# A change to a kernel

A Trainium2 kernel in raw Bass. Each change is traced through the code before it is run; then its result is given, and at the end why.

## The inputs

From the reference program:

~~~python
D_MODEL = 1024
BATCH = 1
SEQ = 256
DEPTH = 2
N_MIXERS = 2
N_META = 16
GRID_W = 64
NA_KH = 8
NA_KW = 16
NA_HEADS = 16
NA_HEAD_DIM = D_MODEL // NA_HEADS
DA_HEADS = 8
DA_HEAD_DIM = D_MODEL // (2 * DA_HEADS)
T5_BUCKETS = 32
T5_MAX_DIST = 128
Q_BLOCK = 128
D_FF = int(math.ceil(8 * D_MODEL / 3 / 128)) * 128
FFN_RES = 0.5
RMS_EPS = 1e-6
N_A_LAYERS = (DEPTH + 1) // 2
N_B_LAYERS = DEPTH // 2
DEPTH_2 = 1
MIX_WIDTH = D_MODEL
ATT_HEADS = 8
ATT_HEAD_DIM = 64
ATT_W = ATT_HEADS * ATT_HEAD_DIM
ROPE_DIM = ATT_HEAD_DIM // 4
ROPE_THETA = 500000.0
MOBA_BLOCK = 256
MOBA_TOPK = 3
Q_BLOCK_2 = 64
MLSTM_HEADS = 4
MLSTM_QK_DIM = 64
MLSTM_V_DIM = 128
ML_QK_W = MLSTM_HEADS * MLSTM_QK_DIM
ML_V_W = MLSTM_HEADS * MLSTM_V_DIM
MLSTM_CHUNK = 64
D_FF_2 = 4 * D_MODEL
EPS = 1e-6
IN_SPLITS = (ATT_W, ATT_W, ATT_W, ML_QK_W, ML_QK_W, ML_V_W, ML_V_W, MLSTM_HEADS, MLSTM_HEADS)
IN_WIDTH = 3 * ATT_W + 2 * ML_QK_W + 2 * ML_V_W + 2 * MLSTM_HEADS
_drawn_inputs = setup_inputs
def setup_inputs(seed=0):
    out = dict(first_inputs(seed))
    for name, value in second_inputs(seed + 1).items():
        if name != "x":
            out[name + "_2"] = value
    return out
def setup_inputs(seed=0):
    import zlib
    import numpy as np
    out = dict(_drawn_inputs(seed))
    spreads = {}
    factors = {'da_subln_g': 3.53,
     'g_mix_pre_2': 3.539,
     'b_igate_2': 64.0,
     'g_mlstm_out_2': 74.02,
     'g_mix_post_2': 16.738,
     'g_mlp_pre_2': 54.027,
     'g_mlp_post_2': 80.216}
    for name, (base, spread) in spreads.items():
        noise = np.random.default_rng([zlib.crc32(name.encode()), seed]).standard_normal(out[name].shape)
        drawn = base * np.exp(spread * noise) if base else spread * noise
        out[name] = __import__('jax').numpy.asarray(drawn.astype(out[name].dtype))
    for name, factor in factors.items():
        out[name] = (out[name] * factor).astype(out[name].dtype)
    return out
~~~

## The kernel

This version passes the check below. Parts that the changes do not touch are left out, as marked.

~~~python
import math
from contextlib import ExitStack
import numpy as np
import concourse.bass as bass
from concourse import mybir
ALU = mybir.AluOpType
ACT = mybir.ActivationFunctionType
AX_X = mybir.AxisListType.X
F32 = mybir.dt.float32
F32R = mybir.dt.float32r
I32 = mybir.dt.int32
P = 128
D = 1024
DC = D // P
NX = 256
NM = 16
NT = NX + NM
# ... lines 18 to 46 left out
NA, DA, MIX, MLP = 1, 4, 6, 7
# ... lines 48 to 52 left out
def phases():
    shapes = []
    for k in range(8):
        if k in (NA, DA, MIX):
            shapes += [(12, 12), (4, 4)]
        elif k == MLP:
# ... lines 59 to 68 left out
def parts_of(phase_index):
    k, second = divmod(phase_index, 2)
    if second and k == MLP:
# ... lines 72 to 84 left out
def program(nc, A, out):
    with ExitStack() as ctx:
        def sem(name):
            return ctx.enter_context(nc.semaphore(name))
# ... lines 89 to 98 left out
        h = sb("h", [P, DC, NT])
        x_hi = sb("x_hi", [P, DC, NT], F32R)
        x_lo_at = cursor[0]
        x_lo = sb("x_lo", [P, DC, NT], F32R)
        y_at = cursor[0]
        y = sb("y", [P, DC, NT])
# ... lines 105 to 110 left out
        scaled = sb("scaled", [P, 4, NT])
        gains = sb("gains", [P, G_COLS])
        ident = sb("ident", [P, P])
# ... lines 114 to 140 left out
        cosined = sb("cosined", [P, DC, NX], F32, c)
        c = [region]
        out_rows = sb("out_rows", [P, 2, D], F32, c)
# ... lines 144 to 178 left out
        tail = sb("tail", [P, DC, 8], F32, c)
        tail_hi = sb("tail_hi", [P, DC, 36], F32R, c)
        tail_lo = sb("tail_lo", [P, DC, 36], F32R, c)
# ... lines 182 to 192 left out
        gate = [sb(f"gate{n}", [4, NX], F32, c) for n in range(11)]
        assert c[0] <= bias_at, (c[0], bias_at)
        acc = ctx.enter_context(nc.psum_tensor("acc", [P, 2, 2, 512], F32))
        aux = ctx.enter_context(nc.psum_tensor("aux", [P, 4, 512], F32))
        acc_flat = acc[:, :, :, :].rearrange("p a b n -> p (a b) n")
        ps_sum = aux[:, 3, :]
        reach = 2 * NT - 1 - NM
        line_dram = nc.dram_tensor("line_dram", (8, P, reach), F32).ap()
        band_dram = nc.dram_tensor("band_dram", (112, GRID_W, 127), F32).ap()
        raw_full = [sem(f"raw_full{i}") for i in range(SLOTS)]
        w_hi_ready = sem("w_hi_ready")
        w_lo_ready = sem("w_lo_ready")
        panel_used = sem("panel_used")
        acc_free = sem("acc_free")
        x_hi_ready = sem("x_hi_ready")
        x_ready = sem("x_ready")
        h_ready = sem("h_ready")
        sq_ready = sem("sq_ready")
        sq_added = sem("sq_added")
        sum_ready = sem("sum_ready")
        sd_ready = sem("sd_ready")
        rstd_ready = sem("rstd_ready")
        scaled_ready = sem("scaled_ready")
        silu_ready = sem("silu_ready")
        hidf_ready = sem("hidf_ready")
        hid_hi_ready = sem("hid_hi_ready")
        hid_ready = sem("hid_ready")
        in_full = sem("in_full")
        tab_full = sem("tab_full")
        const_ready = sem("const_ready")
        rpb_full = sem("rpb_full")
        band_full = sem("band_full")
        bias_full = sem("bias_full")
        masked = sem("masked")
        x_turned = sem("x_turned")
        gains_turned = sem("gains_turned")
        gains_ready = sem("gains_ready")
        line_ready = sem("line_ready")
        line_copied = sem("line_copied")
        line_full = sem("line_full")
        da_bias_full = sem("da_bias_full")
        lam_full = sem("lam_full")
        lam_step = sem("lam_step")
        lam_exp = sem("lam_exp")
        mix_full = sem("mix_full")
        gate_full = sem("gate_full")
        table_loaded = sem("table_loaded")
        out_turned = sem("out_turned")
        out_copied = sem("out_copied")
        out_full = sem("out_full")
        mixers = {}
        for k, tag in ((NA, "na"), (DA, "da"), (MIX, "mix")):
            mixers[k] = {n: sem(f"{tag}_{n}") for n in (
                "proj", "v_turned", "vm_turned", "v_copied", "v_copied_act", "vm_copied", "scores", "logits", "probs", "turned",
                "turned_copied", "turned_rest", "pv", "evicted", "o_step", "o_turned", "sq", "sd", "hi")}
        meta_scores = sem("meta_scores")
        meta_step = sem("meta_step")
        meta_exp = sem("meta_exp")
        meta_turn = sem("meta_turn")
        meta_copied = sem("meta_copied")
        meta_pv = sem("meta_pv")
        tail_step = sem("tail_step")
        tail_hi_ready = sem("tail_hi_ready")
        rope_step = sem("rope_step")
        rope_sin = sem("rope_sin")
        rope_mm = sem("rope_mm")
# ... lines 259 to 278 left out
        def source(phase_index, i, j):
# ... lines 280 to 287 left out
            if k == MLP:
# ... lines 289 to 296 left out
        def attention_units(k):
# ... lines 298 to 305 left out
            elif k == DA:
# ... lines 307 to 325 left out
        def wait(eng, s, value):
            if isinstance(value, int) and value <= 0:
                return
            eng.wait_ge(s, value)
        block = ctx.enter_context(nc.Block())
        @block.sync
        def _(sp):
            def load(phase_index, i, j):
# ... lines 334 to 337 left out
                wait(sp, w_lo_ready, p - 3)
                sp.dma_start(raw[:, slot, 0:nk * CW].rearrange("p (k n) -> p k n", n=CW),
                             source(phase_index, i, j)).then_inc(raw_full[slot], 16)
            sp.dma_start(ident[:, :], A["ident"]).then_inc(in_full, 16)
            sp.dma_start(gain_rows[:, :], A["norm_g"].rearrange("l j (c p) -> (l j c) p", p=P)).then_inc(in_full, 16)
            sp.dma_start(gain_rows2[:, :], A["vectors"]).then_inc(in_full, 16)
            sp.dma_start(x_rows[:, :, :], A["x"][0].rearrange("(t p) d -> p t d", p=P)).then_inc(in_full, 16)
            sp.dma_start(meta_rows[:, :], A["meta_tokens"]).then_inc(in_full, 16)
            def rpb_rows_in(quarter):
                for hd in range(4 * quarter, 4 * quarter + 4):
                    sp.dma_start(bands[7 * hd:7 * hd + 7, 48:79], A["na_rpb"][0, hd, 4:11, :]).then_inc(rpb_full, 16)
            def tables_out(quarter):
                if quarter == 0:
                    sp.wait_ge(rpb_full, 16 * 16)
                    sp.wait_ge(line_copied, 2)
                r, l = slice(28 * quarter, 28 * quarter + 28), slice(2 * quarter, 2 * quarter + 2)
                sp.dma_start(band_dram[r], bands[r, :].unsqueeze(1).broadcast_to([28, GRID_W, 127])).then_inc(band_full, 16)
                sp.dma_start(line_dram[l], line[l, :].unsqueeze(1).broadcast_to([2, P, reach])).then_inc(line_full, 16)
            def diagonals_in(hd):
                row = GRID_W * 127
                for r in range(GRID_H):
                    t, part = divmod(r, 2)
                    sp.dma_start(
# ... lines 361 to 363 left out
            def da_bias_in(hd):
                for t in range(2):
                    base = hd * P * reach - P * t
                    sp.dma_start(da_bias[:, hd, t, 0:NX],
                                 bass.AP(line_dram.tensor, base + NT - 1, [[reach - 1, P], [1, NX]]))\
                        .then_inc(da_bias_full, 16)
                    sp.dma_start(da_bias[:, hd, t, NX:NT],
                                 bass.AP(line_dram.tensor, base + NX - 1, [[reach - 1, P], [1, NM]]))\
                        .then_inc(da_bias_full, 16)
            def between(n, panel):
                if n == 1:
                    if panel == 0:
                        sp.wait_ge(band_full, 16 * 4)
                        for t in range(2):
                            sp.dma_start(na_bias[:, :, t, NX:NT], A["na_meta_bias"][0].partition_broadcast(P))\
                                .then_inc(bias_full, 16)
                    diagonals_in(panel)
                if n == 5:
                    if panel == 0:
                        sp.wait_ge(line_full, 16 * 4)
                        sp.wait_ge(h_ready, DC * (NA + 2))
                    if panel < 8:
                        da_bias_in(panel)
                if n == 11 and panel == 0:
                    sp.wait_ge(h_ready, DC * (DA + 2))
                    for dst, src in ((causal[:, :], A["causal"]), (causal_t[:, :], A["causal_t"]),
# ... lines 390 to 392 left out
                        sp.dma_start(dst, src).then_inc(mix_full, 16)
            for n, ph in enumerate(PHASES):
                bodies = ph.panels // 4
                first = 0
                if n == 0:
                    for j in range(8):
                        load(n, j // 4, j % 4)
                        if j == 4:
                            sp.wait_ge(const_ready, 1)
# ... lines 402 to 404 left out
                        for j in range(4):
                            load(n, i, j)
                            if j % 2 and i > 2:
                                tables_out(2 * (i - 3) + j // 2)
                    first = 5
                if n in (1, 5, 11):
                    for panel in range(ph.panels):
                        load(n, panel // 4, panel % 4)
                        between(n, panel)
                elif bodies - first > 1:
                    with sp.Fori(first, bodies) as i:
                        for j in range(4):
                            load(n, i, j)
                elif bodies > first:
                    for j in range(4):
                        load(n, first, j)
                for j in range(ph.panels % 4):
                    load(n, bodies, j)
            for t in range(2):
                sp.wait_ge(out_copied, 2 * (t + 1))
                sp.dma_start(out[0, P * t:P * t + P, :], out_rows[:, t, :]).then_inc(out_full, 16)
            sp.wait_ge(out_full, 32)
        @block.tensor
        def _(pe):
            def product(o, wh, wl, xh, xl, first, last):
                nc.tensor.matmul(o, wh, xh, start=first, stop=False)
                nc.tensor.matmul(o, wh, xl, start=False, stop=False)
                return nc.tensor.matmul(o, wl, xh, start=False, stop=last)
            def panel(n, i, j, a, pair, chunks, first, last, rhs_hi, rhs_lo, wait_rhs, halfway=None):
                p = i * 4 + (PHASES[n].p0 + j)
                slot = (PHASES[n].p0 + j) % 2
                pe.wait_ge(w_lo_ready, p + 1)
                if first:
                    wait(pe, acc_free, a - 1)
                for q, k in enumerate(chunks):
                    if q == 4 and halfway is not None:
                        halfway()
                    wait_rhs(k)
                    for m in range(2):
                        w = slice(q * CW + m * P, q * CW + m * P + P)
# ... lines 445 to 448 left out
            def from_x(n, split, tokens, sum_event, before_panel=None):
# ... lines 450 to 466 left out
                elif bodies > 1:
# ... lines 468 to 486 left out
            def sum_most(event, tokens):
                pe.wait_ge(sq_added, additions(event + 1))
                wait(pe, sd_ready, event)
# ... lines 490 to 503 left out
            def turn_values(k, b):
# ... lines 505 to 511 left out
                for c in (2 * b, 2 * b + 1):
# ... lines 513 to 521 left out
                    for t in range(2):
                        tr = nc.tensor.transpose(aux[:, b, NX * (c % 2) + P * t:NX * (c % 2) + P * t + P],
                                                 proj[:, src, P * t:P * t + P], ident[:, :])
                tr.then_inc(s["v_turned"], 1)
                if b == 3 and k != MIX:
                    pe.wait_ge(s["v_copied"], 2)
                    for c, src in enumerate(V_SRC[k]):
                        tr = nc.tensor.transpose(aux[0:NM, c // 4, P * (c % 4):P * (c % 4) + P],
                                                 proj[:, src, NX:NT], ident[:, :])
                    tr.then_inc(s["vm_turned"], 1)
            def attention(k, between=None):
# ... lines 533 to 535 left out
                for step in range(n + 2):
# ... lines 537 to 549 left out
                    if step < n:
                        u = step
                        q, kk, w, bias, v0, vw, nb, rest, o = units[u]
                        wait(pe, s["logits"], u - 1)
# ... lines 554 to 556 left out
                    if 1 <= step <= n:
# ... lines 558 to 560 left out
                        wait(pe, s["turned_copied"], u - 1)
                        if rest:
                            wait(pe, s["turned_rest"], u - 1)
                        bank = aux[:, 2 + u % 2, :]
                        for b in range(nb):
                            tr = nc.tensor.transpose(bank[:, P * b:P * b + P], probs[:, u % 2, P * b:P * b + P], ident[:, :])
                        if rest:
                            tr = nc.tensor.transpose(bank[0:NM, 2 * P:3 * P], probs[:, u % 2, NX:NT], ident[:, :])
                        tr.then_inc(s["turned"], 1)
# ... lines 570 to 584 left out
            def turn_heads(k, meta):
# ... lines 586 to 589 left out
                for c in range(8):
# ... lines 591 to 600 left out
                    wait(pe, x_ready, base + c - 3 if c >= 4 else 0)
                    for t in range(2):
                        tr = nc.tensor.transpose(aux[:, c % 4, P * t:P * t + P], o_rows[:, t, P * c:P * c + P], ident[:, :])
                    if meta:
                        tr = nc.tensor.transpose(aux[:, c % 4, NX:NT], o_meta[:, P * c:P * c + P], ident[0:NM, 0:NM])
                    tr.then_inc(s["o_turned"], 1)
            pe.wait_ge(in_full, 16 * 5)
            nc.tensor.transpose(ps_sum[:, 0:96], gain_rows[:, :], ident[0:96, 0:96])
            nc.tensor.transpose(ps_sum[:, 96:G_COLS], gain_rows2[:, :], ident[0:G_COLS - 96, 0:G_COLS - 96])\
                .then_inc(gains_turned, 1)
            for c in range(DC):
                wait(pe, h_ready, c - 2)
                bank = aux[:, c % 3, :]
                for t in range(2):
                    nc.tensor.transpose(bank[:, P * t:P * t + P], x_rows[:, t, P * c:P * c + P], ident[:, :])
                nc.tensor.transpose(bank[:, NX:NT], meta_rows[:, P * c:P * c + P], ident[0:NM, 0:NM])\
                    .then_inc(x_turned, 1)
            pe.wait_ge(tab_full, 32)
            pe.wait_ge(h_ready, DC)
# ... lines 620 to 624 left out
            def gates():
                pe.wait_ge(tail_step, 1)
                for c in range(DC):
                    mm = product(aux[0:36, 2, 0:NX], tail_hi[:, c, :], tail_lo[:, c, :],
                                 x_hi[:, c, 0:NX], x_lo[:, c, 0:NX], c == 0, c == DC - 1)
# ... lines 630 to 642 left out
                    rotate_chunk(4 + m, acc_flat[:, 3, :])
                if step in (4, 8, 12):
                    pe.wait_ge(rope_done, step // 2 + 2)
            ffns = [0, 2, 3, 5]
            for k in range(8):
                _, _, _, tokens, tokens_out = SUBS[k]
                from_x(2 * k, SPLIT_IN[k], tokens, 2 * k,
                       (lambda j: turn_values(k, j)) if k in (NA, DA, MIX) else None)
                if k == NA:
                    s = mixers[NA]
                    def meta_part(step):
                        if step == 3:
                            for hd in range(16):
                                q = slice(64 * (hd % 2), 64 * (hd % 2) + 64)
                                mm = nc.tensor.matmul(
                                    acc_flat[0:NM, 1 + 2 * (hd % 2), NM * (hd // 2):NM * (hd // 2) + NM],
                                    proj[q, hd // 2, NX:NT], proj[q, 8 + hd // 2, NX:NT], start=True, stop=True)
                            mm.then_inc(meta_scores, 1)
                        if step == 12:
                            pe.wait_ge(meta_step, 5)
                            for hd in range(16):
# ... lines 664 to 678 stand in the diff
                if k == DA:
                    attention(k)
                    turn_heads(k, False)
                if k == MIX:
                    s = mixers[k]
                    pe.wait_ge(s["v_copied"], 2)
                    keep_warm(aux[:, 0, :], 8)
                    pe.wait_ge(acc_free, PHASES[2 * k].a0 + 12)
                    pe.wait_ge(gate_step, 11)
                    pe.wait_ge(gate_act, 3)
                    cols = acc_flat[:, 3, :]
                    for t in range(2):
                        nc.tensor.transpose(cols[:, 4 * t:4 * t + 4], gate[6][:, P * t:P * t + P], ident[0:4, 0:4])
                        tr = nc.tensor.transpose(cols[:, 8 + 4 * t:12 + 4 * t], gate[10][:, P * t:P * t + P], ident[0:4, 0:4])
                    tr.then_inc(cols_turned, 1)
                    pe.wait_ge(s["v_copied_act"], 2)
                    for step in range(5):
                        if step < 4:
                            hd = step
                            wait(pe, ml_w, hd - 1)
# ... lines 699 to 715 left out
                            nc.tensor.matmul(o[:, 0:P + 1], wt[:, hd % 2, 0:P], v_ml[:, 0, hd, 0:P + 1],
                                             start=True, stop=True)
                            nc.tensor.matmul(o[:, NX:NX + P + 1], wt[:, hd % 2, P:NX], v_ml[:, 0, hd, 0:P + 1],
                                             start=True, stop=False)
                            nc.tensor.matmul(o[:, NX:NX + P + 1], wt[:, hd % 2, NX:3 * P], v_ml[:, 1, hd, 0:P + 1],
                                             start=False, stop=True).then_inc(ml_pv, 1)
                    attention(k, rope_part)
                    turn_heads(k, False)
                if k in (NA, DA, MIX):
                    from_x(2 * k + 1, SPLIT_HEADS[k], tokens_out, 2 * k + 1)
                elif k == MLP:
                    down(2 * k + 1, 4 * FC // 2, mlp_hi[:, :, :], mlp_lo[:, :, :], MLP_PARTS, 2, tokens_out)
                else:
                    down(2 * k + 1, ffns.index(k) * FC // 2, hid_hi[:, :, 0:tokens], hid_lo[:, :, 0:tokens], FFN_PARTS, 2, tokens_out)
                sum_rest(2 * k + 1, tokens_out)
                if k < 7:
                    keep_warm(aux[:, 0, :], 18)
            pe.wait_ge(h_ready, 9 * DC)
            for t in range(2):
                for b in range(2):
                    for c in range(4):
                        tr = nc.tensor.transpose(aux[:, 2 * t + b, P * c:P * c + P],
                                                 h[:, 4 * b + c, P * t:P * t + P], ident[:, :])
                    tr.then_inc(out_turned, 1)
        @block.scalar
        def _(act):
            def split_ahead(n, i, j):
                ph = PHASES[n]
                local = i * 4 + j if isinstance(i, int) else 4 + j
                nk = chunks_ahead(n, local)
                if nk is None:
                    return
                p = i * 4 + (ph.p0 + j)
                slot = (ph.p0 + j + 2) % SLOTS
                first = n % 2 == 0 and isinstance(i, int) and i == 0 and j == 0
                if first:
                    load_table(ACT.Sqrt)
                act.wait_ge(raw_full[slot], (i + ((ph.p0 + j + 2) // 4 + 1)) * 16)
                act.wait_ge(panel_used, p + 1)
                nc.scalar.activation(w_hi[:, (ph.p0 + j) % 2, 0:nk * CW], raw[:, slot, 0:nk * CW], ACT.Copy)\
                    .then_inc(w_hi_ready, 1)
                if first:
                    deviation(n, SUBS[n // 2][3])
                    if n // 2 not in (NA, DA, MIX, MLP):
                        load_table(ACT.Silu)
            def square(event, pair, src, tokens, bias=None):
                if pair == 0:
                    wait(act, sum_ready, event)
# ... lines 764 to 774 left out
            def load_table(func):
                wait(act, table_loaded, loads[0])
                nc.scalar.activation(warm[:, 1:2], warm[:, 0:1], func).then_inc(table_loaded, 1)
                loads[0] += 1
            def deviation(event, tokens):
                act.wait_ge(sum_ready, event + 1)
                wait(act, rstd_ready, event)
                nc.scalar.activation(sd[:, 0:tokens], ps_sum[:, 0:tokens], ACT.Sqrt, bias=eps[:, 0:1],
                                     scale=1.0 / D).then_inc(sd_ready, 1)
            def split_in(k, behind=None):
                g0, _, _, tokens, _ = SUBS[k]
                for c in range(DC):
                    act.wait_ge(h_ready, DC * k + c + 1)
                    nc.scalar.activation(x_hi[:, c, 0:tokens], h[:, c, 0:tokens], ACT.Copy,
# ... lines 789 to 824 left out
            def attention(k, between=None):
# ... lines 826 to 828 left out
                for u in range(n + 1):
                    if between is not None:
                        between(u)
                    if u < n:
                        w = units[u][2]
                        act.wait_ge(s["logits"], u + 1)
                        wait(act, s["turned"], u - 1)
# ... lines 836 to 838 left out
                    if u >= 1 and units[u - 1][7]:
                        v = u - 1
                        act.wait_ge(s["turned_copied"], v + 1)
                        wait(act, s["pv"], v - 1)
                        nc.scalar.activation(turned[0:NM, v % 2, 2 * P:3 * P], aux[0:NM, 2 + v % 2, 2 * P:3 * P],
                                             ACT.Copy).then_inc(s["turned_rest"], 1)
# ... lines 845 to 849 left out
            def head_squares(idx):
# ... lines 851 to 853 left out
                wait(act, s["sq"], idx - 7)
# ... lines 855 to 857 left out
            def values(k, b):
# ... lines 859 to 864 left out
                nc.scalar.activation(dst, src, ACT.Copy).then_inc(s["v_copied_act"], 1)
                if b == 3 and k != MIX:
                    act.wait_ge(s["vm_turned"], 1)
                    nc.scalar.activation(v_meta[:, :].rearrange("p (a n) -> p a n", a=2), aux[0:NM, 0:2, :],
                                         ACT.Copy).then_inc(s["vm_copied"], 1)
# ... lines 870 to 892 left out
            def first_high(p):
                act.wait_ge(raw_full[p], 16)
                nc.scalar.activation(w_hi[:, p, :], raw[:, p, :], ACT.Copy).then_inc(w_hi_ready, 1)
# ... lines 896 to 899 left out
            for k in range(8):
# ... lines 901 to 903 left out
                if k in (NA, DA, MIX):
# ... lines 905 to 924 left out
                    if k == NA:
# ... lines 926 to 931 left out
                        for c in range(8):
                            act.wait_ge(s["o_turned"], c + 1)
                            nc.scalar.activation(x_hi[:, c, :], aux[:, c % 4, 0:NT], ACT.Copy).then_inc(x_hi_ready, 1)
                        act.wait_ge(lam_step, 2)
                        nc.scalar.activation(lam[:, 2:4], lam[:, 0:2], ACT.Exp).then_inc(lam_exp, 1)
                    if k == DA:
# ... lines 938 to 942 left out
                        for c in range(8):
                            act.wait_ge(s["o_turned"], c + 1)
                            nc.scalar.activation(x_hi[:, c, 0:NX], aux[:, c % 4, 0:NX], ACT.Copy,
                                                 scale=gains[:, G_SUBLN:G_SUBLN + 1]).then_inc(x_hi_ready, 1)
                    if k == MIX:
                        for hd in range(4):
                            act.wait_ge(ml_logw, hd + 1)
                            act.wait_ge(cols_copied, 2)
                            wait(act, ml_w, hd - 1)
# ... lines 952 to 960 left out
                        for c in range(8):
# ... lines 962 to 967 left out
                            nc.scalar.activation(x_hi[:, c, 0:NX], src, ACT.Copy).then_inc(x_hi_ready, 1)
                    if k == DA:
                        split_ahead(n, 2, 3)
                elif k == MLP:
                    def step(i, j):
# ... lines 973 to 975 left out
                        nc.scalar.activation(mlp_hi[:, bass.ds(i * 8 + 2 * j, 2), :], z[:, j % 2, 1, :, 0:NX], ACT.Copy)\
                            .then_inc(hid_hi_ready, 1)
                    bodies(n, step)
                else:
                    before = ffns.index(k) * FC // 2
                    def step(i, j):
                        split_ahead(n, i, j)
                        a, u, unit = i * 4 + (ph.a0 + j), j // 2, i * 2 + (before + j // 2)
                        if j % 2 == 0:
                            act.wait_ge(acc_free, a + 1)
                            nc.scalar.activation(z[:, u, 0, :, 0:tokens], z[:, u, 0, :, 0:tokens], ACT.Silu)\
                                .then_inc(silu_ready, 1)
                        else:
                            act.wait_ge(hidf_ready, unit + 1)
                            nc.scalar.activation(hid_hi[:, bass.ds(i * 4 + (j // 2) * 2, 2), 0:tokens],
                                                 z[:, u, 1, :, 0:tokens], ACT.Copy).then_inc(hid_hi_ready, 1)
                    bodies(n, step)
                output_steps(n + 1, k)
                if k < 7:
                    split_in(k + 1)
            for g in range(4):
                act.wait_ge(out_turned, g + 1)
                nc.scalar.activation(out_rows[:, g // 2, 512 * (g % 2):512 * (g % 2) + 512], aux[:, g, :], ACT.Copy)\
                    .then_inc(out_copied, 1)
        @block.vector
        def _(dve):
            def split_ahead(n, i, j):
                ph = PHASES[n]
                local = i * 4 + j if isinstance(i, int) else 4 + j
                nk = chunks_ahead(n, local)
                if nk is None:
                    return
                p = i * 4 + (ph.p0 + j)
                slot, part = (ph.p0 + j + 2) % SLOTS, (ph.p0 + j) % 2
                dve.wait_ge(panel_used, p + 1)
                dve.wait_ge(w_hi_ready, p + 3)
                nc.vector.tensor_tensor(w_lo[:, part, 0:nk * CW], raw[:, slot, 0:nk * CW],
                                        w_hi[:, part, 0:nk * CW].bitcast(F32), ALU.subtract).then_inc(w_lo_ready, 1)
            def reciprocal(event, tokens):
                dve.wait_ge(sd_ready, event + 1)
                nc.vector.reciprocal(rstd[:, event % 2, 0:tokens], sd[:, 0:tokens]).then_inc(rstd_ready, 1)
                dve.wait_ge(rstd_ready, event + 1)
            def low_part(k, c):
                g0, _, _, tokens, _ = SUBS[k]
                dve.wait_ge(x_hi_ready, 8 * SPLIT_IN[k] + c + 1)
                nc.vector.scalar_tensor_tensor(
                    out=x_lo[:, c, 0:tokens], in0=h[:, c, 0:tokens], scalar=gains[:, g0 + c:g0 + c + 1],
                    in1=x_hi[:, c, 0:tokens].bitcast(F32), op0=ALU.mult, op1=ALU.subtract).then_inc(x_ready, 1)
            def residual(k):
                _, g1, _, _, tokens = SUBS[k]
                dve.wait_ge(acc_free, PHASES[2 * k + 1].a0 + 4)
                reciprocal(2 * k + 1, tokens)
                for c in range(DC + 3):
                    if c < DC:
                        wait(dve, h_ready, DC * (k + 1) + c - 3 if c >= 4 else 0)
                        nc.vector.scalar_tensor_tensor(
                            out=scaled[:, c % 4, 0:tokens], in0=y[:, c, 0:tokens],
                            scalar=gains[:, g1 + c:g1 + c + 1], in1=rstd[:, 1, 0:tokens],
                            op0=ALU.mult, op1=ALU.mult).then_inc(scaled_ready, 1)
                    if c >= 3 and k < 7:
                        low_part(k + 1, c - 3)
                last = PHASES[2 * k + 1].panels - 1
                split_ahead(2 * k + 1, last // 4, last % 4)
            def first_step(i, j):
                return isinstance(i, int) and i == 0 and j == 0
            def sum_first(n, i, j, tokens):
                if first_step(i, j):
                    split_ahead(n, i, j)
                    reciprocal(n, tokens)
            def spread(event, tokens, count=2):
                return rstd[:, event % 2, 0:tokens].unsqueeze(1).broadcast_to([P, count, tokens])
            def evacuate(n, a, pair, tokens, dst, p, factor=None):
                dve.wait_ge(panel_used, p + 1)
                src = acc[:, pair, :, 0:tokens]
                if factor is None:
                    ins = nc.vector.tensor_tensor(dst, src, spread(0, tokens), ALU.mult)
                else:
                    ins = nc.vector.scalar_tensor_tensor(out=dst, in0=src, scalar=factor, in1=spread(0, tokens),
                                                         op0=ALU.mult, op1=ALU.mult)
# ... lines 1055 to 1070 left out
            def output_steps(n, k):
# ... lines 1072 to 1074 left out
                def step(i, j):
                    local = 4 * i + j
                    p = ph.p0 + local
                    if (local + 1) % groups_of == 0:
                        g = local // groups_of
                        dve.wait_ge(sq_ready, 4 * (2 * k + 1) + g + 1)
                        if k == NA:
                            for m in range(2):
                                b = G_NA_BO + 2 * g + m
                                ins = nc.vector.tensor_scalar(y[:, 2 * g + m, 0:tokens], acc[:, g % 2, m, 0:tokens],
                                                              gains[:, b:b + 1], None, ALU.add)
# ... lines 1086 to 1099 left out
            def attention(k, between=None):
# ... lines 1101 to 1103 left out
                for u in range(n + 1):
                    if between is not None:
                        between(u)
                    if u < n:
                        q, kk, w, bias, v0, vw, nb, rest, o = units[u]
                        dve.wait_ge(s["scores"], u + 1)
                        wait(dve, s["probs"], u - 1)
                        nc.vector.tensor_tensor_reduce(
                            out=logits[:, u % 2, 0:w], in0=aux[:, u % 2, 0:w], in1=bias, scale=-1.0,
                            scalar=3e38, op0=ALU.add, op1=ALU.min, accum_out=neg_max[:, u:u + 1])\
                            .then_inc(s["logits"], 1)
                    if u >= 1:
# ... lines 1116 to 1118 left out
                        wait(dve, s["pv"], v - 1)
# ... lines 1120 to 1125 left out
            def da_evict(idx):
# ... lines 1127 to 1135 left out
                nc.vector.tensor_scalar(scaled[:, 0, 0:P], acc_flat[:, hd % 4, P:2 * P], row_recip[:, u + 1:u + 2],
                                        None, ALU.mult).then_inc(s["proj"], 1)
                dve.wait_ge(s["proj"], 3 * idx + 3)
                nc.vector.scalar_tensor_tensor(
                    out=o_rows[:, t, P * hd:P * hd + P], in0=acc_flat[:, hd % 4, 0:P], scalar=row_recip[:, u:u + 1],
                    in1=scaled[:, 0, 0:P], op0=ALU.mult, op1=ALU.subtract).then_inc(s["evicted"], 1)
# ... lines 1142 to 1155 left out
            def mix_part(i, j):
                if (i, j) == (0, 2):
# ... lines 1158 to 1163 left out
                    nc.vector.tensor_scalar(turns[:, :], angle[:, :], 1.0 / (2 * math.pi), magic, ALU.mult, ALU.add)\
# ... lines 1165 to 1171 left out
                    for nn, cc in enumerate((c1, c2, c3)):
                        nc.vector.scalar_tensor_tensor(out=angle[:, :], in0=turns[:, :], scalar=-cc, in1=angle[:, :],
                                                       op0=ALU.mult, op1=ALU.add).then_inc(rope_turns, 1)
# ... lines 1175 to 1181 left out
                    nc.vector.tensor_scalar(turns[:, :], turns[:, :], math.pi / 2, None, ALU.add).then_inc(rope_step, 1)
                    nc.vector.memset(v_ml[:, :, :, P:P + 1], 1.0)
                if (i, j) == (2, 0):
# ... lines 1185 to 1192 left out
                    nc.vector.tensor_scalar(gate[0][:, :], gate[0][:, :], gate_bias[:, 0:1], None, ALU.add)\
# ... lines 1194 to 1196 left out
                    nc.vector.tensor_scalar(gate[1][:, :], gate[4][:, :], gate_bias[:, 1:2], None, ALU.add)\
# ... lines 1198 to 1201 left out
                if (i, j) == (2, 2):
# ... lines 1203 to 1207 left out
                    nc.vector.tensor_tensor_scan(gate[5][:, :], gate[7][:, :], gate[3][:, :], 0.0, ALU.mult, ALU.add)\
# ... lines 1209 to 1216 left out
                    nc.vector.tensor_tensor(gate[9][:, :], gate[5][:, :], gate[4][:, :], ALU.add).then_inc(gate_step, 1)
            def rope_chunk(c, bank):
# ... lines 1219 to 1223 left out
                nc.vector.tensor_tensor(proj[:, c, 0:NX], cosined[:, c, :], rotated[:, c // 4, :], ALU.add)\
# ... lines 1225 to 1234 left out
            for _, g1, factor, _, _ in SUBS:
                if factor != 1.0:
                    nc.vector.tensor_scalar(gains[:, g1:g1 + DC], gains[:, g1:g1 + DC], factor, None, ALU.mult)
            nc.vector.tensor_scalar(gains[:, G_SUBLN:G_SUBLN + 1], gains[:, G_SUBLN:G_SUBLN + 1],
                                    1.0 - LAMBDA_INIT, None, ALU.mult).then_inc(gains_ready, 1)
            for c in range(DC):
                dve.wait_ge(x_turned, c + 1)
                nc.vector.tensor_copy(h[:, c, :], aux[:, c % 3, 0:NT]).then_inc(h_ready, 1)
# ... lines 1243 to 1248 left out
            for c in range(DC):
# ... lines 1250 to 1255 left out
            for m in range(2):
                nc.vector.tensor_tensor_reduce(
                    out=lam_in[:, 2 * m, :], in0=lam_in[:, 2 * m, :], in1=lam_in[:, 2 * m + 1, :], scale=1.0,
                    scalar=0.0, op0=ALU.mult, op1=ALU.add, accum_out=lam[:, m:m + 1]).then_inc(lam_step, 1)
            ffns = [0, 2, 3, 5]
            for k in range(8):
# ... lines 1262 to 1264 left out
                if k in (NA, DA, MIX):
                    s = mixers[k]
                    def step(i, j):
                        p, a = i * 4 + (ph.p0 + j), i * 4 + (ph.a0 + j)
                        queries = i == 2 and (k != MIX or j < 2)
                        if k == NA:
                            wait(dve, s["proj"], 4 * i + j - 1)
# ... lines 1272 to 1283 left out
                    if k == NA:
# ... lines 1285 to 1288 left out
                        def meta_part(u):
                            if u == 4:
                                dve.wait_ge(meta_scores, 1)
                                for odd in range(2):
                                    ins = nc.vector.tensor_tensor(
                                        meta_probs[:, odd:16:2, :],
                                        acc_flat[0:NM, 1 + 2 * odd, 0:P].rearrange("p (a b) -> p a b", a=8),
                                        na_bias[0:NM, odd:16:2, 0, NX:NT], ALU.add)
                                ins.then_inc(meta_step, 1)
                            if u == 5:
                                dve.wait_ge(meta_step, 1)
                                nc.vector.reduce_max(meta_stat[:, 0, :], mp, AX_X).then_inc(meta_step, 1)
                            if u == 6:
                                dve.wait_ge(meta_step, 2)
                                nc.vector.tensor_tensor(mp, mp, wide(0), ALU.subtract).then_inc(meta_step, 1)
                            if u == 9:
                                dve.wait_ge(meta_exp, 1)
                                nc.vector.reduce_sum(meta_stat[:, 1, :], mp, AX_X).then_inc(meta_exp, 1)
                            if u == 10:
                                dve.wait_ge(meta_exp, 2)
                                nc.vector.reciprocal(meta_stat[:, 2, :], meta_stat[:, 1, :]).then_inc(meta_step, 1)
                            if u == 11:
                                dve.wait_ge(meta_step, 4)
                                nc.vector.tensor_tensor(mp, mp, wide(2), ALU.mult).then_inc(meta_step, 1)
                            if u == 13:
                                dve.wait_ge(meta_turn, 1)
                                nc.vector.tensor_copy(meta_turned[:, :, :].rearrange("p a b -> p (a b)"),
# ... lines 1316 to 1323 stand in the diff
                        evict_rows(k, 8)
                        for c in range(8):
                            dve.wait_ge(x_hi_ready, 8 * SPLIT_HEADS[k] + c + 1)
                            nc.vector.tensor_tensor(x_lo[:, c, :], aux[:, c % 4, 0:NT], x_hi[:, c, :].bitcast(F32),
                                                    ALU.subtract).then_inc(x_ready, 1)
                        dve.wait_ge(lam_exp, 1)
                        nc.vector.tensor_tensor(lam[:, 4:5], lam[:, 2:3], lam[:, 3:4], ALU.subtract).then_inc(lam_exp, 1)
                        dve.wait_ge(lam_exp, 2)
                        nc.vector.tensor_scalar(lam[:, 5:6], lam[:, 4:5], LAMBDA_INIT, None, ALU.add).then_inc(lam_exp, 1)
                    if k == DA:
                        dve.wait_ge(lam_exp, 3)
                        dve.wait_ge(da_bias_full, 16 * 32)
                        attention(k)
                        dve.wait_ge(s["sd"], 1)
                        nc.vector.reciprocal(stat[:, 2, :], stat[:, 1, :]).then_inc(s["sd"], 1)
# ... lines 1339 to 1351 left out
                    if k == MIX:
# ... lines 1353 to 1357 left out
                        for step_ in range(5):
                            if step_ < 4:
# ... lines 1360 to 1362 left out
                                nc.vector.tensor_tensor(ex[:, hd % 2, 0:NX], neg[:, 0:NX], causal_t[:, :], ALU.add)
                                nc.vector.tensor_tensor(ex[:, hd % 2, NX:3 * P], neg[:, P:NX], causal_t[:, 0:P], ALU.add)\
                                    .then_inc(ml_logw, 1)
                            if step_ >= 1:
                                hd = step_ - 1
                                dve.wait_ge(ml_exp, hd + 1)
                                wait(dve, ml_pv, hd - 1)
# ... lines 1370 to 1436 left out
                elif k == MLP:
# ... lines 1438 to 1459 left out
                        evacuate(n, a, j % 2, tokens, z[:, u, j % 2, :, 0:tokens], p)
                        if not first_step(i, j):
                            split_ahead(n, i, j)
                        if j % 2:
                            dve.wait_ge(silu_ready, unit + 1)
                            dve.wait_ge(acc_free, a + 1)
                            up = z[:, u, 1, :, 0:tokens]
                            nc.vector.tensor_tensor(up, up, z[:, u, 0, :, 0:tokens], ALU.mult).then_inc(hidf_ready, 1)
                            dve.wait_ge(hid_hi_ready, unit + 1)
                            dst = bass.ds(i * 4 + (j // 2) * 2, 2)
                            nc.vector.tensor_tensor(hid_lo[:, dst, 0:tokens], up, hid_hi[:, dst, 0:tokens].bitcast(F32),
                                                    ALU.subtract).then_inc(hid_ready, 1)
                    bodies(n, step)
                if k == 0:
                    dve.wait_ge(line_full, 16 * 4)
                    dve.wait_ge(band_full, 16 * 4)
                output_steps(n + 1, k)
                residual(k)
        @block.gpsimd
        def _(pool):
            def add_squares(event, tokens):
                for pair in range(1, 3 if event % 2 else 4):
                    pool.wait_ge(sq_ready, 4 * event + pair + 1)
                    wait(pool, sq_added, additions(event) + pair - 1)
                    nc.gpsimd.tensor_tensor(sq_sum[:, :, 0:tokens], sq_sum[:, :, 0:tokens],
                                            sq[:, pair % 2, :, 0:tokens], ALU.add).then_inc(sq_added, 1)
            def add_branch(k, tokens):
                for c in range(DC):
                    pool.wait_ge(scaled_ready, DC * k + c + 1)
                    nc.gpsimd.tensor_tensor(h[:, c, 0:tokens], h[:, c, 0:tokens], scaled[:, c % 4, 0:tokens], ALU.add)\
                        .then_inc(h_ready, 1)
            for k in range(8):
                add_squares(2 * k, SUBS[k][3])
                if k == NA:
                    pool.wait_ge(bias_full, 16 * (1 + 64 + 2))
                    for hd in range(16):
                        for t in range(2):
                            b = na_bias[:, hd, t, 0:NX].rearrange("p (y x) -> p y x", y=4)
                            nc.gpsimd.tensor_tensor(b, b, na_mask[:, :].unsqueeze(1).broadcast_to([P, 4, GRID_W]),
                                                    ALU.add).then_inc(masked, 1)
                if k == MIX:
                    pool.wait_ge(mix_full, 16 * 7)
                    nc.gpsimd.memset(tail_hi[:, :, :].bitcast(F32), 0.0)
                    nc.gpsimd.memset(tail_lo[:, :, :].bitcast(F32), 0.0).then_inc(tail_hi_ready, 1)
                    pool.wait_ge(tail_hi_ready, 1)
# ... lines 1505 to 1525 left out
def shape_constants():
# ... lines 1527 to 1541 left out
    for hd in range(4):
# ... lines 1543 to 1548 left out
    return {"ident": np.eye(P, dtype=f), "onehot": onehot, "na_mask": na_mask, "causal": causal,
# ... lines 1550 to 1568 left out
~~~

## The check

Each version is built for the chip and then run in the instruction-level simulator with its race detector on. The run must end, and the outputs must be finite and agree with the reference within bounds. A version can fail by a data race, a semaphore race, a deadlock, NaN or inf, wrong values, a read of memory that it has not written, or a refusal by the build. The simulator fills memory that was never written with NaN and refuses most reads of bytes that still belong to an earlier tile.

## Change 1, to the kernel above

~~~diff
--- before.py
+++ after.py
@@ -664,15 +664,15 @@
                                 tr = nc.tensor.transpose(acc_flat[0:NM, 3, NM * hd:NM * hd + NM], meta_probs[:, hd, :],
                                                          ident[0:NM, 0:NM])
                             tr.then_inc(meta_turn, 1)
-                        if step in (14, 15):
+                        if 14 <= step < 18:
                             if step == 14:
                                 pe.wait_ge(meta_copied, 1)
-                            for hd in range(8 * (step - 14), 8 * (step - 14) + 8):
+                            for hd in range(4 * (step - 14), 4 * (step - 14) + 4):
                                 mm = nc.tensor.matmul(acc_flat[0:NM, 1 + 2 * (hd // 8), 64 * (hd % 8):64 * (hd % 8) + 64],
                                                       meta_turned[:, hd, :], v_meta[:, 64 * hd:64 * hd + 64],
                                                       start=True, stop=True)
                             mm.then_inc(meta_pv, 1)
-                        if step == 18:
+                        if step == 19:
                             pe.wait_ge(meta_copied, 2)
                     attention(k, meta_part)
                     turn_heads(k, True)
@@ -1316,8 +1316,8 @@
                                                       acc_flat[0:NM, 3, 0:NX]).then_inc(meta_copied, 1)
                             if u in (20, 24):
                                 evict_rows(NA, 0, (u // 4 - 5,))
-                            if u == 17:
-                                dve.wait_ge(meta_pv, 2)
+                            if u == 18:
+                                dve.wait_ge(meta_pv, 4)
                                 nc.vector.tensor_copy(o_meta[:, 0:512], acc_flat[0:NM, 1, :])
                                 nc.vector.tensor_copy(o_meta[:, 512:D], acc_flat[0:NM, 3, :]).then_inc(meta_copied, 1)
                         attention(k, meta_part)
~~~

### Trace

1. Hunks in order.
 - PE `meta_part`: the meta PV matmuls move from two steps of 8 heads (14, 15) to four steps of 4 heads (14 to 17). Banks `acc_flat` 1 and 3, partitions 0:16; `meta_pv` now reaches 4 instead of 2.
 - PE: the wait for `meta_copied` 2 moves from step 18 to step 19.
 - DVE `meta_part`: the copy of banks 1 and 3 into `o_meta` moves from u == 17 to u == 18 and waits for `meta_pv` 4.

2. Head coverage. Step 14 gives heads 0..3, step 15 gives 4..7, step 16 gives 8..11, step 17 gives 12..15. The bank is `1 + 2 * (hd // 8)`, so steps 14 and 15 fill bank 1 and steps 16 and 17 fill bank 3. Columns are `64 * (hd % 8)`, 0 to 511 in each bank. All 16 heads are written once. Each is a single start/stop matmul, so a later `start=True` clears bits but not data, and no partial sum is open. This closes.

3. Counts. `mm.then_inc(meta_pv, 1)` stands outside the head loop, so there are four increments, after steps 14, 15, 16 and 17. `dve.wait_ge(meta_pv, 4)` is met only by the last. Matmuls complete in program order, so 4 covers both banks.

4. Is bank 3 still holding transposes when the PV writes it? The step 12 transposes fill bank 3, columns 0:256. DVE copies them at u == 13 and increments `meta_copied`; PE waits for 1 at step 14. The bank 3 writes at step 16 come later on PE. Closed by `pe.wait_ge(meta_copied, 1)`.

5. Can the moved waits deadlock? PE at step 19 needs the DVE copy at u = 18. That needs `meta_pv` 4 from PE step 17 and DVE's own iteration 17, whose turned block (16) was transposed by PE at step 17. Nothing there needs PE step 19. No cycle is seen.

6. Which ordinary writes use banks 1 and 3? PE runs `for step in range(n + 2)`: scores for unit step, transposes for unit step - 1 (`if 1 <= step <= n`), and so PV for unit step - 2. The PV lines and `attention_units` are left out. Printed evidence on banks: meta scores use banks 1 and 3 from step 3, meta PV uses them to step 17, and DVE evicts a first half by `evict_rows(NA, 0, ...)` at u = 20 and 24, with `evict_rows(k, 8)` after the loop. Two token tiles of 16 heads by 64 columns fill four banks, so heads 0..7 (units 0..15) fit banks 0 and 2, and heads 8..15 (units 16..31) fit banks 1 and 3. Unit 16 has its PV at step 18, exactly where the old wait stood.

7. Question: with the wait at step 19, does anything hold unit 16's PV until the `o_meta` copy has read banks 1 and 3? It needs the turned probabilities of unit 16. DVE produces the turned copy of v = u - 1 in iteration u = 17. The new meta copy is in `between(18)`, called at the head of iteration 18, after that increment. So `turned_copied` 17 says nothing about the copy.

8. Other handshakes in step 18. Scores for unit 18 wait on `wait(pe, s["logits"], u - 1)`, value 17, which DVE iteration 16 gives. Transposes for unit 17 wait on `turned_copied` 16; their probabilities come from ACT at u = 17 after `act.wait_ge(s["logits"], u + 1)`, value 18, given in DVE iteration 17. The `turned_rest` increment for unit 16 follows `turned_copied` 17, also from iteration 17. None needs iteration 18.

9. Before the change the copy was at the head of u = 17, ahead of logits 18 and `turned_copied` 17 in DVE order, and step 18 waited explicitly for it as well. Both protections are gone. The new wait at step 19 comes after unit 16's PV has been issued.

10. Consequence. DVE reads `acc_flat[0:NM, 1, :]` at u = 18 while PE may write unit 16's result (head 8) into bank 1 across all partitions, including 0:16 and columns that hold meta head 0. The Trainium skill's PSUM page says a TensorE write and a VectorE read in one bank and quadrant at once is a collision, and asks for a semaphore guard by bank. If the matmul lands first, `o_meta` is also wrong. Unit 17, touching bank 3, comes at step 19 behind the wait and is safe.

11. Weighing. Counts, coverage and progress are sound. The fault is the wait placed one step late: unit 16's PV against the `o_meta` copy, unordered on every schedule. It rests on the unit-to-bank layout inferred from the printed eviction halves. The forecast is a data race on bank 1, reported before any value is compared.

Verdict before the run: it fails with a data race (chance of passing: 5 in 100).

### Result

The version failed with a data race.

~~~text
PsumBankConflict: PSUM bank conflict (core 0): PE WRITE(acc) and the earlier DVE READ(acc) both use PSUM bank 1, partitions 0-31, and nothing orders them: the earlier instruction is DVE instruction #227 and engine PE is only synchronized with DVE instructions through #226.
Prior Instruction I-13130 : DVE TensorCopy wait:S[meta_pv]>=4 out=[dt.float32@o_meta_92_set:[[1024, 16], [1, 512]]] in=[dt.float32@acc_set+512:[[2048, 16], [1, 512]]] 
Current Instruction I-2990 :  PE Matmult wait:S[na_turned_rest]>=17 out=[dt.float32@acc_set+512:[[2048, 128], [1, 64]]] in=[dt.float32@v_rows_90_set+512:[[2048, 128], [1, 64]], dt.float32@turned_98_set:[[768, 128], [1, 128]]] start_tensor_calc=True stop_tensor_calc=False tile_size=(128, 128) tile_position=(0, 0) 
~~~

## Trying a fix

Steps 7, 9 and 10 already found this fault: DVE #227 is the bank 1 `o_meta` copy at `u == 18`, and PE's matmul behind `na_turned_rest` 17 is unit 16's PV. PE knows DVE only through #226. Moving the copy back before `turned_copied` 17 orders it, wherever PE's left-out lines call `between`.

~~~diff
--- before.py
+++ after.py
@@ -1317,5 +1317,5 @@
                             if u in (20, 24):
                                 evict_rows(NA, 0, (u // 4 - 5,))
-                            if u == 18:
+                            if u == 17:
                                 dve.wait_ge(meta_pv, 4)
                                 nc.vector.tensor_copy(o_meta[:, 0:512], acc_flat[0:NM, 1, :])
~~~

At the head of iteration 17 both copies precede `turned_copied` 17, on which ACT's `turned_rest` 17 and so unit 16's PV depend. The risk is a cycle, since DVE now waits there for `meta_pv` 4 from PE step 17. That step needs logits 16, probabilities of unit 16 and turned copies through 16, all obtainable from DVE iterations up to 16. The four-step PV stays, and the wait at 19 remains satisfiable. Left-out waits are the remaining doubt. Chance of passing: 90 in 100.

The patched version passed the check.

The run confirms that the race is gone and that the wait for `meta_pv` 4 at `u == 17` closes no cycle; nothing ran on a chip. It does not show where PE calls `between`. The patch cures the fault and keeps the four-step PV. It gives up the later copy, so DVE waits for PE's step 17 one iteration sooner. Another likely place is the wait, back at `step == 18`. "Turned copies through 16" rests partly on left-out PV lines.

## Why change 1 failed

The deciding rule, in the message and on the skill's PSUM page, is that a PE write and a DVE read of one bank and quadrant must be ordered. In the kernel before the change, the copy sat ahead of the DVE increment that the PV already needed, and PE also had an explicit wait for it at step 18, whose place relative to the PV is in left-out lines. The skill page reports that such overlaps raise `PSUM_COLLISION` on trn2 with mostly wrong reads, so a chip is exposed whenever the two overlap (not run).

The trace in hindsight. The forecast before the run was right, and steps 7 to 9 decided it. Step 6 rested on left-out PV and unit lines; the message confirms its bank for unit 16. It also settles that the `turned_rest` handshake of step 8 gives no order over a copy made in iteration 18. Unit 17 using bank 3, in step 10, remains unshown. The patched version bears out the first protection of step 9: with the copy back at `u == 17`, the check passed although PE's explicit wait stayed at step 19. That the old wait at step 18 protected the bank as well is not shown, since the call of `between` in PE's loop is left out.

To carry over. When a PSUM side job is shifted inside a pipelined loop, find the first main-loop write to each borrowed bank and check that something orders the last read before it, for example a wait of its own, or a semaphore value that the write already needs and that a compute instruction of the reading engine gives after the read (not a trailing nop). Count which iteration supplies each such value.
